# A change to a kernel

A Trainium2 kernel in raw Bass. Each change is traced through the code before it is run; then its result is given, and at the end why.

## The inputs

From the reference program:

~~~python
D_MODEL = 1024
BATCH = 1
SEQ = 256
DEPTH = 2
D_FF = 2816
EPS = 1e-6
NSA_HEADS = 8
NSA_KV_GROUPS = 2
HEAD_DIM = 64
NSA_WIDTH = NSA_HEADS * HEAD_DIM
KV_WIDTH = NSA_KV_GROUPS * HEAD_DIM
CMP_BLOCK = 32
CMP_STRIDE = 16
CMP_HIDDEN = 128
SLC_BLOCK = 64
RATIO = SLC_BLOCK // CMP_STRIDE
SLC_TOP_N = 16
WINDOW = 512
Q_BLOCK = 128
FORCE_BONUS = 1e4
CONV_WIDTH = 512
CONV_K = 3
IN_SIZES = (NSA_WIDTH, 3 * NSA_HEADS, KV_WIDTH, KV_WIDTH, KV_WIDTH, KV_WIDTH,
            KV_WIDTH, KV_WIDTH, CONV_WIDTH, CONV_WIDTH, CONV_WIDTH)
IN_COLS = sum(IN_SIZES)
IN_SPLITS = tuple(int(s) for s in np.cumsum(IN_SIZES)[:-1])
MIX_OUT = NSA_WIDTH + CONV_WIDTH
RWKV_HEAD = 64
RWKV_HEADS = D_MODEL // RWKV_HEAD
DECAY_LORA = 64
AAA_LORA = 64
GATE_LORA = 128
LNX_EPS = 64e-5
DEPTH_2 = 1
MEM_LEN = 256
SSD_HEADS = 16
SSD_HEAD_DIM = 64
SSD_INNER = SSD_HEADS * SSD_HEAD_DIM
SSD_GROUPS = 4
SSD_STATE = 128
SSD_CONV = 4
SSD_CHUNK = 128
ATT_HEADS = 16
ATT_HEAD_DIM = 64
KV_RANK = 256
def setup_inputs(seed=0):
    out = dict(first_inputs(seed))
    for name, value in second_inputs(seed + 1).items():
        if name != "x":
            out[name + "_2"] = value
    for name, value in third_inputs(seed + 2).items():
        if name != "x":
            out[name + "_3"] = value
    return out
def setup_inputs(seed=0):
    import zlib
    import numpy as np
    out = dict(_drawn_inputs(seed))
    spreads = {}
    factors = {'gla_b_gate_3': 3.42, 'gla_norm_3': 35.028, 'kv_norm_3': 23.006, 'swa_sinks_3': 64.0}
    for name, (base, spread) in spreads.items():
        noise = np.random.default_rng([zlib.crc32(name.encode()), seed]).standard_normal(out[name].shape)
        drawn = base * np.exp(spread * noise) if base else spread * noise
        out[name] = __import__('jax').numpy.asarray(drawn.astype(out[name].dtype))
    for name, factor in factors.items():
        out[name] = (out[name] * factor).astype(out[name].dtype)
    return out
~~~

## The kernel

This version passes the check below. Parts that the changes do not touch are left out, as marked.

~~~python
import itertools
from contextlib import ExitStack
import numpy as np
import concourse.bass as bass
from concourse import mybir
P = 128
D = 1024
FF = 2816
NF = FF // P
T1 = 256
T3 = 272
NPAR = 2
# ... lines 13 to 30 left out
COLS, NCOL = table(
# ... lines 32 to 34 left out
    + [(f"ln{i}_{s}_2", 8) for i in range(1, 5) for s in "gb"]
    + [("conv_w_2", 64), ("conv_b_2", 16), ("d_skip_2c", 8), ("ssd_norm_w_2", 8), ("kv_norm_w_2", 2)]
    + [("norm_gains_3", 96), ("kv_norm_3", 8), ("gla_b_gate_3", 4), ("gla_norm_3", 2)])
ROWS, NROW = table([("dt_bias_2", 16), ("a_log_2", 16), ("d_skip_2", 16), ("swa_sinks_3", 16)])
NEAR = 257
CSTS, NCST = table([
    ("ident", 128), ("ones", 128), ("half", 1), ("alibi", 512), ("alibi_cmp", 32), ("m64", 256), ("suf64", 128),
    ("chunk", 2), ("level", 320), ("mask64", 128), ("id64", 64), ("nlow", 64), ("nup", 64), ("tri128", 128), ("suf128", 128), ("swa", 288), ("swab", 128), ("cos", 272), ("sin", 272), ("turn", 128),
    ("reset", 272)])
def constants():
    c = np.zeros((P, NCST), np.float32)
# ... lines 46 to 51 left out
    put("ident", np.eye(P))
# ... lines 53 to 94 left out
def bc(ap, *shape):
    full = list(ap.shape) + list(shape)
    for _ in shape:
# ... lines 98 to 107 left out
class Line:
# ... lines 109 to 135 left out
    def mm(self, o, a, b, first=True, final=True, loose=False):
        return self.e.matmul(o, a, b, start=first, stop=final, skip_group_check=loose)
    def mm3(self, o, a, b, first=True, final=True, loose=False):
        self.mm(o, a[0], b[0], first, False, loose)
        self.mm(o, a[0], b[1], False, False, loose)
        return self.mm(o, a[1], b[0], False, final, loose)
    def tr(self, o, a, ident):
        return self.e.transpose(o, a, ident)
def p3(ap, k):
    return ap.rearrange("p (k t) -> p k t", k=k)
class Weights:
    def __init__(self, K):
        self.K, self.units = K, []
        self.raw, at = K.place("raw", NRAW * UNIT)
        self.lo_ = K.alias("lo", at, NRAW * UNIT)
        self.hi_, _ = K.place("hi", NHI * UNIT, F32R)
# ... lines 152 to 154 left out
        self.his, self.before, self.last = [], [], {}
    def add(self, *aps, spare=None, at=()):
        first, at = len(self.units), list(at)
        for i, ap in enumerate(aps):
            w, key = first + i, self.nring % NHI
# ... lines 160 to 168 left out
        return first
# ... lines 170 to 205 left out
            pe.wait_ge(self.cvp, w // 3 + 1)
        else:
            pe.wait_ge(self.cvl, w - w // 3 + 1)
    def used(self, w):
        return self.done, w + 1
class K:
    def __init__(self, nc, ctx, d, out):
        self.nc, self.ctx, self.d, self.out = nc, ctx, d, out
        self.sems, self.count, self.owns, self.nown = {}, {}, [], 0
        self.mem = self.hybrid = None
# ... lines 216 to 223 stand in the diff
        l, at = self.place("hT_lo", 8 * T3)
        self.Lf, self.L = p3(l[:, :], 8), p3(self.alias("hl", at, 8 * T3)[:, :], 8)
        self.HL = (self.H, self.L)
        self.yT = p3(self.place("yT", 8 * T3)[0][:, :], 8)
        self.sq_, at = self.place("sq", 8 * T3)
        self.sq, self.sqR = p3(self.sq_[:, :], 8), p3(self.alias("sqr", at, 8 * T3)[:, :], 8)
        self.rstd = p3(self.place("rstd", 3 * T3)[0][:, :], 3)
        self.tmp = p3(self.place("tmp", 4 * T3)[0][:, :], 4)
        self.small, _ = self.place("small", 464)
        self.NA = (nc.sbuf_usable_end - self.at) // 4 // 16 * 16
        self.A, self.Aat = self.place("arena", self.NA)
# ... lines 235 to 240 stand in the diff
        return self.nc.alloc_sbuf_tensor_at(name, [P, n], dt, offset=at), at
    def alias(self, name, at, n, dt=F32R):
        return self.nc.alloc_sbuf_tensor_at(name, [P, n], dt, offset=at)
    def over(self, name, start, k, T):
        return p3(self.alias(name, self.Aat + 4 * start, k * T)[:, :], k)
    def carve(self, start=0):
        pos = self.pos = [start]
        def buf(n, *shape):
            v = self.A[:, pos[0]:pos[0] + n]
            pos[0] += n
# ... lines 251 to 271 left out
    def c(self, name, j=None, w=128):
        at, n = CSTS[name]
        if j is None:
            return self.cst[:, at:at + n]
        return self.cst[:, at + j * w:at + (j + 1) * w]
    def col(self, name, j):
        at = COLS[name][0] + j
        return self.cols[:, at:at + 1]
    def row(self, name):
        at, n = ROWS[name]
        return self.rows[:, at:at + n]
def tiles(T):
    return ((0, 0, P), (1, P, P)) + (((2, T1, T3 - T1),) if T == T3 else ())
class Enter:
    def __init__(self, K):
        self.K = K
# ... lines 288 to 290 left out
    def sp(self, sp):
        K, W = self.K, self.K.W
        W.load(sp, 0, 1)
        sp.e.dma_start(K.cols[:, 0:8], K.d["cols"][:, 0:8]).then_inc(self.cg, 16)
# ... lines 295 to 298 left out
        sp.e.dma_start(K.cst[:, 0:NEAR], K.d["cst"][:, 0:NEAR]).then_inc(self.cl, 16)
        sp.e.dma_start(K.cols[:, 8:], K.d["cols"][:, 8:]).then_inc(self.cl, 16)
# ... lines 301 to 305 left out
    def all(self, e):
        e.wait_ge(*self.gains())
        e.wait_ge(*self.loaded())
    def tables(self, pool):
        K, late = self.K, self.asked
# ... lines 311 to 313 left out
        pool.e.dma_start(K.cst[:, NEAR:NCST], K.d["cst"][:, NEAR:NCST]).then_inc(self.c2, 16)
        pool.e.dma_start(K.rows[:, :], K.d["rows"].broadcast_to([P, NROW])).then_inc(self.c2, 16)
    def have(self, e):
        e.wait_ge(self.c2, 32)
# ... lines 318 to 327 left out
        self.K, self.prev, self.ol = K, prev, K.sem("out")
# ... lines 329 to 343 left out
class Norm:
    def __init__(self, K, T, mult, add, bank, sq=None):
        self.K, self.T, self.mult, self.add, self.bank = K, T, mult, add, bank
        self.sq = K.sq if sq is None else sq
# ... lines 348 to 350 left out
        self.out = K.ps[bank + 1][:, 0:T]
    def sums(self, pe, parts, first=True, final=True):
        K, ps = self.K, self.K.ps[self.bank]
        last = len(parts) - 1
        for i, (k, ready) in enumerate(parts):
            pe.wait_ge(*ready)
            for m, c, n in tiles(self.T):
                t = pe.mm(ps[0:n, m:m + 1], self.sq[:, k, c:c + n], K.ones[:, 0:1], first and i == 0 and m == 0,
                          final and i == last, True)
        if final:
            t.then_inc(self.sum.h, 1)
    def variance(self, dve, over=None, then=None):
        ps = self.K.ps[self.bank]
# ... lines 364 to 381 left out
    def spread(self, pe):
        K = self.K
        pe.wait_ge(*self.rs(0))
        for m, c, n in tiles(self.T):
            t = pe.mm(self.out[:, c:c + n], self.r[0:n, m:m + 1].broadcast_to([n, P]), K.ident[0:n, 0:n])
        t.then_inc(self.spr.h, 1)
class RmsExit:
    BANK = 6
    def __init__(self, K, T, down, gain, j, half, over=None, sq=None):
        self.K, self.T, self.down, self.over = K, T, down, over
        self.sq = K.sq if sq is None else sq
        self.gain = lambda k: K.col(gain, j * 8 + k)
        f = 4.0 if half else 1.0
        self.norm = Norm(K, T, f / D, f * 1e-6, self.BANK, self.sq)
        self.y, self.ysq, self.pr, self.xu = [K.sig(*a) for a in (("y", 8), ("ysq", 8), ("pair", 3), ("xu", 8))]
        down.early = self.early
    def early(self, pe, n):
        if n == 6:
            pe.wait_ge(*self.y(0))
            self.norm.sums(pe, [(0, self.pr(0))], True, False)
# ... lines 402 to 409 stand in the diff
            act.wait_ge(*self.down.bank(n))
            act.act(self.sq[:, n, 0:T], self.down.ps(n)[:, 0:T], ACT.Square).then_inc(self.ysq.h, 1)
            if n in (1, 4):
                self.K.W.hi(act, self.down.upto(4 + n // 4))
    def dve(self, dve):
        K, T = self.K, self.T
        for n in range(8):
            if n == 6:
                self.norm.variance(dve, self.over)
            dve.wait_ge(*self.ysq(n))
            dve.cp(K.yT[:, n, 0:T], self.down.ps(n)[:, 0:T]).then_inc(self.y.h, 1)
            if n in (1, 3, 5):
                k = n - 1
                dve.tt(self.sq[:, k, 0:T], self.sq[:, k, 0:T], self.sq[:, k + 1, 0:T], ALU.add).then_inc(self.pr.h, 1)
# ... lines 424 to 433 left out
        K, T = self.K, self.T
# ... lines 435 to 441 left out
class LayerExit:
    def __init__(self, K, T, down, n, half):
        self.K, self.T, self.down, self.n = K, T, down, n
        self.f = 2.0 if half else 1.0
        self.norm = Norm(K, T, 1.0 / D, self.f * self.f * 1e-5, 6)
        self.y, self.mn, self.yc, self.ysq, self.pr = [
            K.sig(*a) for a in (("y", 8), ("mean", 1), ("yc", 8), ("ysq", 8), ("pair", 3))]
        self.yn, self.xa = K.sig("yn", 8), K.sig("xa", 8)
        self.mean = down.ps(2)
    def means(self, pe):
        K, T = self.K, self.T
        pe.wait_ge(*self.y(2))
        for k in range(8):
            pe.wait_ge(*self.y(k))
            t = pe.mm(self.mean[:, 0:T], K.ones, K.yT[:, k, 0:T], k == 0, k == 7)
        t.then_inc(self.mn.h, 1)
# ... lines 458 to 466 stand in the diff
        for k in range(8):
            act.wait_ge(*self.yc(k))
            act.act(K.sq[:, k, 0:T], K.yT[:, k, 0:T], ACT.Square).then_inc(self.ysq.h, 1)
    def dve(self, dve):
        K, T = self.K, self.T
        for n in range(8):
            dve.wait_ge(*self.down.bank(n))
            dve.stt(K.yT[:, n, 0:T], K.xT[:, n, 0:T], ALPHA * self.f, self.down.ps(n)[:, 0:T],
                    ALU.mult, ALU.add).then_inc(self.y.h, 1)
            if n in (2, 4):
# ... lines 477 to 479 left out
        for k in range(8):
            y = K.yT[:, k, 0:T]
            dve.stt(y, self.mean[:, 0:T], -1.0 / D, y, ALU.mult, ALU.add).then_inc(self.yc.h, 1)
            if k in (3, 5, 7):
                i = k - 3
                dve.wait_ge(*self.ysq(i + 1))
                dve.tt(K.sq[:, i, 0:T], K.sq[:, i, 0:T], K.sq[:, i + 1, 0:T], ALU.add).then_inc(self.pr.h, 1)
# ... lines 487 to 493 left out
        K, T = self.K, self.T
# ... lines 495 to 498 left out
        K, T = self.K, self.T
# ... lines 500 to 504 left out
class Lazy:
    def __init__(self, K, T, prev, gain, j, kept=True, led=False, bank=4):
        self.K, self.T, self.prev, self.led = K, T, prev, led
        self.lead = None
        self.gain = lambda k: K.col(gain, j * 8 + k)
        self.hh, self.hl, self.sq, self.pr = [K.sig(*a) for a in (("hh", 8), ("hl", 8), ("sq", 8), ("pair", 4))]
        if kept:
            self.rs = K.sig("rstd", 1)
        self.norm = Norm(K, T, 1.0 / D, 1e-6, bank)
        self.start = isinstance(prev, Enter)
        self.var, self.after = K.small[:, 0:3], 4e-6
    def act(self, act):
        K, T = self.K, self.T
        if self.start:
            act.wait_ge(*K.enter.gains())
# ... lines 520 to 522 left out
            K.enter.all(act)
# ... lines 524 to 535 left out
    def square(self, act, k):
        act.act(self.K.sq[:, k, 0:self.T], self.K.xT[:, k, 0:self.T], ACT.Square).then_inc(self.sq.h, 1)
    def dve(self, dve):
        K, T = self.K, self.T
        if self.start:
            dve.wait_ge(*K.enter.gains())
# ... lines 542 to 548 left out
        if self.start:
            K.W.lo(dve, 4)
            K.enter.all(dve)
# ... lines 552 to 554 left out
        K, T = self.K, self.T
        dve.stt(K.L[:, k, 0:T], K.xT[:, k, 0:T], self.gain(k), K.H[:, k, 0:T].bitcast(F32),
                ALU.mult, ALU.subtract).then_inc(self.hl.h, 1)
    def variance(self, dve):
        K, T = self.K, self.T
        for k in (0, 2, 4, 6):
            dve.wait_ge(*self.sq(k + 1))
            dve.tt(K.sq[:, k, 0:T], K.sq[:, k, 0:T], K.sq[:, k + 1, 0:T], ALU.add).then_inc(self.pr.h, 1)
        self.norm.variance(dve, then=(self.var, self.after))
# ... lines 564 to 572 left out
        self.K, self.T, self.prev, self.lead = K, T, lead, lead
        self.gain = lambda k: K.col(gain, j * 8 + k)
        self.hh, self.hl, self.rs = [K.sig(*a) for a in (("hh", 8), ("hl", 8), ("rstd", 1))]
        self.norm, self.start = lead.entry.norm, False
# ... lines 577 to 593 left out
        self.K, self.T, self.prev = K, T, prev
        self.hh, self.hl = K.sig("hh", 8), K.sig("hl", 8)
    def act(self, act):
        K, T = self.K, self.T
# ... lines 598 to 604 left out
        K, T = self.K, self.T
# ... lines 606 to 612 left out
            dve.tt(K.L[:, k, 0:T], K.xT[:, k, 0:T], K.H[:, k, 0:T].bitcast(F32),
                   ALU.subtract).then_inc(self.hl.h, 1)
    def pool(self, pool):
        self.prev.upd_pool(pool)
class Full:
    def __init__(self, K, T, prev, gain, j=0, parts=True):
        self.K, self.T, self.prev, self.parts = K, T, prev, parts
        self.gain = lambda k: K.col(gain, j * 8 + k)
        self.sq, self.wh = K.sig("sq", 8), K.sig("whole", 8)
        if parts:
# ... lines 623 to 630 stand in the diff
            self.prev.upd_act(act, k)
            act.wait_ge(*self.prev.x(k))
            act.act(K.sq[:, k, 0:T], K.xT[:, k, 0:T], ACT.Square).then_inc(self.sq.h, 1)
        for k in range(8 * self.parts):
            act.wait_ge(*self.wh(k))
            act.act(K.H[:, k, 0:T], K.sq[:, k, 0:T], ACT.Copy).then_inc(self.hh.h, 1)
    def dve(self, dve):
        K, T = self.K, self.T
        for k in range(8):
            self.prev.upd_dve(dve, k)
        self.norm.variance(dve)
        dve.wait_ge(*self.norm.spr(0))
        for k in range(9):
            if k < 8:
                dve.wait_ge(*self.prev.x(k))
                dve.stt(K.sq[:, k, 0:T], K.xT[:, k, 0:T], self.gain(k), self.norm.out,
                        ALU.mult, ALU.mult).then_inc(self.wh.h, 1)
            if k and self.parts:
                dve.wait_ge(*self.hh(k - 1))
                dve.tt(K.L[:, k - 1, 0:T], K.sq[:, k - 1, 0:T], K.H[:, k - 1, 0:T].bitcast(F32),
# ... lines 651 to 654 left out
class Down:
    BANKS = (6, 7, 0, 1, 2, 3, 4, 5)
    def __init__(self, K, T, name, src, nk, ready, free=None, spare=()):
        self.K, self.T, self.src, self.nk, self.ready, self.free = K, T, src, nk, ready, free
        self.u = K.W.add(*[K.d[name][j] for j in range(nk)], spare=spare, at=range(nk - len(spare), nk))
        self.after = self.u + nk
# ... lines 661 to 668 left out
    def bank(self, n):
        return self.fin(n) if n < 7 else self.K.W.used(self.u + self.nk - 1)
    def pe(self, pe):
        K, T, nk = self.K, self.T, self.nk
# ... lines 673 to 698 left out
class Ffn:
    def __init__(self, K, T, wg, wu, wd, entry, exit_):
        self.K, self.T, self.entry = K, T, entry
# ... lines 702 to 713 left out
    def firsts(self, pe, u, banks):
        K, T = self.K, self.T
        for k in range(8):
            pe.wait_ge(*self.entry.hh(k))
            for i, bank in enumerate(banks):
                K.W.need(pe, u + i)
                hi, lo = K.W.col(u + i, k)
                pe.mm(bank[:, 0:T], hi, K.H[:, k, 0:T], k == 0, False)
                pe.mm(bank[:, 0:T], lo, K.H[:, k, 0:T], False, False)
            pe.wait_ge(*self.entry.hl(k))
            for i, bank in enumerate(banks):
                t = pe.mm(bank[:, 0:T], K.W.col(u + i, k)[0], K.L[:, k, 0:T], False, k == 7)
# ... lines 726 to 728 left out
        K, T = self.K, self.T
# ... lines 730 to 733 left out
    def pe(self, pe):
        K, T = self.K, self.T
# ... lines 736 to 747 left out
        if start:
            K.enter.all(pe)
        if self.lazy and not lead:
            self.entry.norm.sums(pe, [(2 * i, self.entry.pr(i)) for i in range(4)])
# ... lines 752 to 769 left out
        K, T, W, u = self.K, self.T, self.K.W, self.u
# ... lines 771 to 794 left out
        K, T, W, u = self.K, self.T, self.K.W, self.u
# ... lines 796 to 818 left out
    def pool(self, pool):
        K, W, u = self.K, self.K.W, self.u
        self.entry.pool(pool)
        W.lo_pool(pool, u + 8)
        if u == 0:
            K.enter.all(pool)
        if self.lazy:
            self.entry.root(pool)
        for j in range(NF):
            W.lo_pool(pool, u + max(2 * j + 7, 9))
            if j == 2 and u == 0:
                K.enter.tables(pool)
# ... lines 831 to 841 left out
class Param:
    def __init__(self, K, slot, *loads):
        self.K, self.slot, self.loads = K, slot, loads
        self.name = f"par{slot}"
        K.count[self.name] = K.count.get(self.name, 0) + 16 * len(loads)
        self.v = K.count[self.name]
    def view(self, i=0):
        off, w, p0, p1, _ = self.loads[i]
        return self.K.par[p0:p1, self.slot * SLOT + off:self.slot * SLOT + off + w]
    def load(self, pool):
        for i, (_, _, _, _, src) in enumerate(self.loads):
            pool.e.dma_start(self.view(i), src).then_inc(self.K.sem(self.name), 16)
    def have(self):
        return self.K.sem(self.name), self.v
class Mixer:
    def lin(self, pe, u, ps, src, T, ready=None):
# ... lines 858 to 864 left out
    def first(self, pe, u, banks, src, T, high, low):
        W = self.K.W
        for k in range(8):
            pe.wait_ge(*high(k))
            for i, bank in enumerate(banks):
                W.need(pe, u + i)
                for j, w in enumerate(W.col(u + i, k)):
                    pe.mm(bank[:, 0:T], w, src[0][:, k, 0:T], k == j == 0, False)
            pe.wait_ge(*low(k))
            for i, bank in enumerate(banks):
                t = pe.mm(bank[:, 0:T], W.col(u + i, k)[0], src[1][:, k, 0:T], False, k == 7)
                if k == 7:
                    t.then_inc(W.done, 1)
class Nsa(Mixer):
    def __init__(self, K, entry, exit_):
        K.begin()
        self.K, self.entry = K, entry
# ... lines 882 to 886 left out
        self.kp = [buf(2 * T1, 2, T1) for _ in range(2)]
# ... lines 888 to 894 left out
        spare = [K.alias(f"nsas{i}", K.Aat + 4 * (K.pos[0] + UNIT * i), UNIT)[:, :] for i in range(3)]
# ... lines 896 to 910 left out
        self.sc, self.mx, self.ex, self.pr, self.tr, self.pta, self.pv, self.oh, self.ol = [
# ... lines 912 to 917 left out
    def bank(self, j):
        return self.K.ps[j % 4]
    def pe(self, pe):
        K, W, ps, ev = self.K, self.K.W, self.K.ps, self.ev
        src = K.HL
        self.entry.pe(pe)
        self.first(pe, self.u, ps[0:4], src, T1, self.entry.hh, self.entry.hl)
        wg = p3(self.pg.view(), 8)
        pe.wait_ge(*self.pg.have())
        for m in range(2):
            for k in range(8):
                t = pe.mm(ps[4][:, m * 24:m * 24 + 24], K.sq[:, k, m * P:(m + 1) * P], wg[:, k, :], k == 0, k == 7)
        t.then_inc(self.gt.h, 1)
        for j in range(4, 20):
            pe.wait_ge(*ev(j - 4))
            self.lin(pe, self.u + j, self.bank(j), src, T1)
# ... lines 934 to 961 left out
    def hidden(self, pe, s):
        w1 = self.pw[s].view().rearrange("p (j n) -> p j n", j=16)
        pe.wait_ge(*self.pw[s].have())
# ... lines 965 to 970 left out
    def compressed(self, pe, s):
        K = self.K
        w2 = K.cols[:, NCOL:NCOL + P]
# ... lines 974 to 981 left out
        K, m, u = self.K, w // 4, w % 4
# ... lines 983 to 997 left out
        K = self.K
# ... lines 999 to 1008 left out
    def few_turn(self, pe):
        pe.wait_ge(*self.fp(0))
        for i in range(4):
            for h in range(4):
                t = pe.tr(self.few_bank(i)[0:15, h * P:(h + 1) * P], self.S3[:, i // 2, i % 2 * 4 + h, 0:15],
                          self.K.ident)
# ... lines 1015 to 1017 left out
    def turn(self, pe, w):
        K, m, u = self.K, w // 4, w % 4
        pe.wait_ge(*self.pr(w))
# ... lines 1021 to 1024 left out
        for r in range(2):
            h, b = 2 * u + r, K.ps[5 + r]
            for x in range(2):
                for c in range(m + 1):
                    at = (x * (m + 1) + c) * P
                    t = pe.tr(b[:, at:at + P], self.S[:, h, x, c * P:(c + 1) * P], K.ident)
        t.then_inc(self.tr.h, 1)
    def values(self, pe, w):
        K, m, u = self.K, w // 4, w % 4
# ... lines 1034 to 1048 left out
    def act(self, act):
        K, W, ps, ev = self.K, self.K.W, self.K.ps, self.ev
        self.entry.act(act)
        for j in range(22):
            act.wait_ge(*W.used(self.u + j))
            p = self.bank(j)
            if j < 4:
                act.act(self.qT[:, j, :], p[:, 0:T1], ACT.Copy, scale=0.125).then_inc(ev.h(j), 1)
            elif j in (6, 7):
                for i in range(2):
                    rows, k = p[64 * i:64 * i + 64, 0:T1], self.kD[("ks", "kw")[j - 6]]
                    act.act(k[0:64, i, :], rows, ACT.Copy)
                    t = act.act(k[64:128, i, :], rows, ACT.Copy)
# ... lines 1062 to 1120 left out
    def dve(self, dve):
        K, W, ps, ev = self.K, self.K.W, self.K.ps, self.ev
        self.entry.dve(dve)
        K.enter.have(dve)
        dve.mark(dve.e.memset(self.z[:, :, 0:2], 0.0))
        dve.wait_ge(*self.gt(0))
        for j in range(22):
            dve.wait_ge(*W.used(self.u + j))
            p = self.bank(j)
            if j in (4, 5):
                k = self.kp[j - 4]
                for i in range(2):
                    rows = p[64 * i:64 * i + 64, :]
                    dve.cp(k[0:64, i, 0:T1], rows[:, 0:T1])
                    t = dve.cp(k[64:128, i, 0:T1 - 1], rows[:, 1:T1])
# ... lines 1136 to 1168 left out
    def blocks(self, dve, s):
        K = self.K
# ... lines 1171 to 1173 left out
        for x in range(2):
            t = dve.tt(self.E[:, s, 8 * x:8 * x + 8], kv4[:, 0:16:2, :, x:x + 15],
                       bc(K.cols[:, pe_at + 8 * x:pe_at + 8 * x + 8], 2, 15), ALU.add)
        t.then_inc(self.cE.h, 1)
    def keep(self, dve, s):
        K = self.K
# ... lines 1180 to 1188 left out
        K, z, t = self.K, self.z, self.K.tmp[:, c, 0:T1]
# ... lines 1190 to 1207 left out
        K = self.K
# ... lines 1209 to 1234 left out
    def rowmax(self, dve, w):
        K, m, u = self.K, w // 4, w % 4
        nk = P * (m + 1)
        mx, _ = self.st[u]
# ... lines 1239 to 1249 left out
    def probs(self, dve, w):
        m, u = w // 4, w % 4
        nk = P * (m + 1)
        _, den = self.st[u]
# ... lines 1254 to 1264 left out
        t.then_inc(self.pr.h, 1)
    def pool(self, pool):
        W = self.K.W
        pool.wait_ge(*self.K.enter.loaded())
        self.K.enter.tables(pool)
# ... lines 1270 to 1280 left out
class Rwkv(Mixer):
    C0 = float(np.exp(np.float64(-0.5)))
    EVERY, HOPS, NB, NS = 5, 23, 8, 5
    def __init__(self, K, entry, exit_):
        K.begin()
        self.K, self.entry = K, entry
# ... lines 1287 to 1302 left out
        hf, lf, y, sq, tmp = [flat(v) for v in (K.Hf, K.Lf, K.yT, K.sq, K.tmp)]
# ... lines 1304 to 1307 left out
        self.T = [s[:, 1536:2048].rearrange("p (i x c) -> p i x c", i=2, x=4) for s in slots]
        self.ex = [v[:, 0:1024].rearrange("p (i c) -> p i c", i=4) for v in (y, sq)]
        self.vec = [v[:, 1024:2048].rearrange("p (i c) -> p i c", i=4) for v in (y, sq)]
# ... lines 1311 to 1330 left out
        names = ("p0", "ex", "vd", "vp", "t0", "ara", "bkd", "s0", "m4", "l0", "tm", "tt", "gt", "ge", "mv", "y0",
                 "ysq", "yvar", "ypow", "y1", "y2")
# ... lines 1333 to 1339 left out
        spare = [K.alias(f"rws{i}", K.Aat + 4 * (2048 + UNIT * i), UNIT)[:, :] for i in range(3)]
# ... lines 1341 to 1346 left out
    def reg(self, buf, i):
        m, _, cs = self.at(i)
# ... lines 1349 to 1369 left out
    def project(self, pe, n, banks, more=None):
        K, W = self.K, self.K.W
        x = self.xm[n]
        for q in range(8):
# ... lines 1374 to 1384 left out
            if more:
                more(q)
    def projected(self, n, b):
        return self.pd(3 * n + b) if b < 3 else self.K.W.used(self.u + 8 * n + 7)
    def pe(self, pe):
        K, ps = self.K, self.K.ps
# ... lines 1391 to 1393 left out
        pe.wait_ge(*self.p1.have())
# ... lines 1395 to 1403 left out
        pe.wait_ge(*self.p2.have())
# ... lines 1405 to 1424 left out
    def pe_hop(self, pe, i, s):
        K, ps = self.K, self.K.ps
# ... lines 1427 to 1444 left out
        elif s == 1:
            pe.wait_ge(*self.vd(i))
            for x in range(4):
                for u in range(2):
                    at = x % 2 * 256 + u * P
                    t = pe.tr(ps[x // 2][:, at:at + P], self.vec[ln][:, x, u * P:(u + 1) * P], K.ident)
# ... lines 1451 to 1462 left out
        elif s == 3:
# ... lines 1464 to 1469 left out
            if i == 0:
                pe.wait_ge(*self.pg.have())
# ... lines 1472 to 1534 left out
        elif s == 22 and m:
            b = self.Sb(i, 0)
            pe.wait_ge(*self.y2(i))
            for q in range(2):
                for mm in range(2):
                    at = (2 * q + mm) * P
                    t = pe.tr(b[:, at:at + P], self.r[:, mm, (2 * hg + q) * P:(2 * hg + q + 1) * P], K.ident)
# ... lines 1542 to 1610 left out
        K, ps, C0 = self.K, self.K.ps, self.C0
# ... lines 1612 to 1653 left out
    def dve(self, dve):
        K, W, T = self.K, self.K.W, T1
        self.entry.dve(dve)
        K.enter.have(dve)
        h, xx = K.sq, K.yT
# ... lines 1659 to 1691 left out
    def mix_part(self, dve, n):
        K, q = self.K, n % 8
        dve.stt(K.tmp[:, q % 4, 0:T1], K.yT[:, q, 0:T1], K.col("l1_mu", (2, 0, 3)[n // 8] * 8 + q), K.sq[:, q, 0:T1],
# ... lines 1695 to 1698 left out
        K, q = self.K, n % 8
# ... lines 1700 to 1708 left out
    def keys(self, dve):
# ... lines 1710 to 1716 left out
        dve.wait_ge(*self.pk.have())
# ... lines 1718 to 1744 left out
        K, ps = self.K, self.K.ps
        m, hg, cs = self.at(i)
        ln, sl = i % 2, i % self.NS
        T, M4 = self.T[sl], self.M4[sl]
# ... lines 1749 to 1836 left out
    def pool(self, pool):
        W = self.K.W
        pool.wait_ge(*self.K.enter.loaded())
        self.K.enter.tables(pool)
        self.K.enter.have(pool)
# ... lines 1842 to 1858 left out
    def pool_hop(self, pool, i, s):
        K = self.K
# ... lines 1861 to 1863 left out
        if s == 0:
# ... lines 1865 to 1878 left out
            if i < 2:
                pool.turn()
                pool.wait_ge(*self.pg.have())
# ... lines 1882 to 1888 left out
        elif s == 20:
# ... lines 1890 to 1894 left out
            pool.wait_ge(*self.pn.have())
# ... lines 1896 to 1908 left out
class Hybrid(Mixer):
    def __init__(self, K, entry, exit_):
        K.begin()
        K.hybrid = self
        self.K, self.entry = K, entry
        d, sg = K.d, K.own
        self.pt = Param(K, 0, (0, 256, 0, P, d["tokw"]), (256, 512, 0, P, d["kidx"]))
        cols = [("xbc", 16), ("z_2", 8), ("g_ssd", 8), ("ckv", 2), ("qidx", 8)]
        self.u = K.W.add(*[d[n][j] for n, c in cols for j in range(c)])
# ... lines 1918 to 1970 left out
        self.s1, self.mx, self.ex, self.pr, self.tr, self.pta, self.pv, self.oh, self.ol = [
# ... lines 1972 to 1974 left out
        self.mm, self.ma, self.mh, self.ml = [sg("hy_" + x, 8) for x in ("mm", "ma", "mh", "ml")]
        spare = [K.alias(f"hys{i}", K.Aat + 4 * (a3 + 2048 + UNIT * i), UNIT)[:, :] for i in range(3)]
# ... lines 1977 to 1981 left out
    def bank(self, j):
# ... lines 1983 to 1985 left out
    def pe(self, pe):
        K, W, ps, ev = self.K, self.K.W, self.K.ps, self.ev
        self.first(pe, self.u, ps[0:4], K.HL, T1, self.entry.hh, self.entry.hl)
        tw, kw = [p3(self.pt.view(i), 8) for i in range(2)]
        pe.wait_ge(*self.pt.have())
# ... lines 1991 to 1997 left out
        for j in range(4, 42):
            pe.wait_ge(*ev(j - (4 if j < 16 else 2)))
            self.lin(pe, self.u + j, self.bank(j), K.HL, T1)
# ... lines 2001 to 2056 left out
    def cumulate(self, pe):
        K, ps = self.K, self.K.ps
        pe.wait_ge(*self.avd(0))
        K.enter.have(pe)
# ... lines 2061 to 2063 left out
    def turn_x(self, pe, i):
# ... lines 2065 to 2070 left out
        for q in range(4):
            pe.wait_ge(*self.sx(4 * hf + q))
            t = pe.tr(self.K.ps[2 + i][:, q * P:(q + 1) * P], self.xs[:, 4 * hf + q, m * P:(m + 1) * P], self.K.ident)
        t.then_inc(self.xtr.h, 1)
    def turn_b(self, pe):
        pe.wait_ge(*self.t0(0))
        for q in range(4):
            pe.wait_ge(*self.sx(8 + q))
            t = pe.tr(self.K.ps[6][:, q * P:(q + 1) * P], self.BC[:, q, 0:P], self.K.ident)
# ... lines 2080 to 2091 left out
    def group(self, pe, n):
        m, gr = n // 4, n % 4
        tc = slice(m * P, (m + 1) * P)
        G, L, _ = self.gbanks(n)
# ... lines 2096 to 2123 left out
    def y_sums(self, pe):
        K = self.K
        for j in range(8):
            pe.wait_ge(*self.yq(j))
            for m in range(2):
                at = 2 * (j // 2) + m
                t = pe.mm(K.ps[2][:, at:at + 1], K.sq[:, j, m * P:(m + 1) * P], K.ones[:, 0:1],
                          j == 0 and m == 0, j == 7, True)
        t.then_inc(self.ysum.h, 1)
    def y_spread(self, pe):
        K = self.K
        pe.wait_ge(*self.yw(0))
        for b in range(2):
            for x in range(4):
                t = pe.mm(K.ps[3 + b][:, x * P:(x + 1) * P],
                          self.nr[:, 4 * b + x:4 * b + x + 1].broadcast_to([P, P]), K.ident)
            t.then_inc(self.ysp.h, 1)
    def c_sums(self, pe):
        K = self.K
# ... lines 2143 to 2156 left out
        W, ps = self.K.W, self.K.ps
# ... lines 2158 to 2173 left out
        W, ps = self.K.W, self.K.ps
# ... lines 2175 to 2190 left out
        K, m, u = self.K, w // 8, w % 8
# ... lines 2192 to 2200 left out
    def turn(self, pe, w):
        K, m, u = self.K, w // 8, w % 8
        pe.wait_ge(*self.pr(w))
# ... lines 2204 to 2207 left out
        for r in range(2):
            for c in range(m + 1):
                at = (r * (m + 1) + c) * P
                t = pe.tr(K.ps[4 + w % 2][:, at:at + P], self.S[:, w % 4, r, c * P:(c + 1) * P], K.ident)
        t.then_inc(self.tr.h, 1)
    def values(self, pe, w):
        K, m, u = self.K, w // 8, w % 8
# ... lines 2215 to 2225 left out
    def act(self, act):
        K, W, ps, ev = self.K, self.K.W, self.K.ps, self.ev
# ... lines 2228 to 2231 left out
        for j in range(43):
            if j < 42:
                if not 32 <= j < 34:
                    act.wait_ge(*W.used(self.u + j))
                    p = self.bank(j)[:, 0:T1]
# ... lines 2237 to 2255 left out
            if j == 2:
# ... lines 2257 to 2262 left out
                K.enter.have(act)
# ... lines 2264 to 2282 left out
            if 29 < j < 34:
                for q in (2 * (j - 30), 2 * (j - 30) + 1):
                    act.wait_ge(*self.yz(q))
                    act.act(K.sq[:, q, 0:T1], self.yss[:, q, :], ACT.Square).then_inc(self.yq.h, 1)
# ... lines 2287 to 2363 left out
    def dve(self, dve):
        K, W, ps, ev = self.K, self.K.W, self.K.ps, self.ev
        self.entry.dve(dve)
        K.enter.have(dve)
        self.steps(dve)
        dve.mark(dve.e.memset(self.uu[:, :, 0:3], 0.0))
        for j in range(43):
# ... lines 2371 to 2374 left out
            elif 32 <= j < 34:
                dve.wait_ge(*W.used(self.u + j))
                dve.cp(self.cT[:, j - 32, :], self.bank(j)[:, 0:T1]).then_inc(ev.h(j), 1)
# ... lines 2378 to 2456 left out
        for k in range(8):
            dve.wait_ge(*self.dssd.bank(k))
# ... lines 2459 to 2482 left out
        for k in range(9):
            if k < 8:
                dve.wait_ge(*self.datt.bank(k))
# ... lines 2486 to 2503 left out
        K = self.K
# ... lines 2505 to 2518 left out
        K, u, v = self.K, self.uu[:, j % 4, :], self.K.tmp[:, j % 4, 0:T1]
# ... lines 2520 to 2526 left out
    def decay(self, dve, n):
        K, m, gr = self.K, n // 4, n % 4
        G, L, _ = self.gbanks(n)
# ... lines 2530 to 2551 left out
        K = self.K
# ... lines 2553 to 2580 left out
    def rowmax(self, dve, w):
        K, m, u = self.K, w // 8, w % 8
        nk = P * (m + 1)
        mx, _ = self.st[w % 4]
        S = self.S[:, w % 4, :, 0:nk]
# ... lines 2586 to 2595 left out
    def probs(self, dve, w):
        nk = P * (w // 8 + 1)
        _, den = self.st[w % 4]
# ... lines 2599 to 2604 left out
        t.then_inc(self.pr.h, 1)
    def pool(self, pool):
        K, W = self.K, self.K.W
        pool.wait_ge(*K.enter.loaded())
        K.enter.tables(pool)
# ... lines 2610 to 2635 left out
class Mem(Mixer):
    def __init__(self, K, entry, exit_):
        K.begin()
        self.K, self.entry = K, entry
# ... lines 2640 to 2646 left out
        spare = [K.alias(f"mes{i}", K.Aat + 4 * (10240 + UNIT * i), UNIT)[:, :] for i in range(3)]
# ... lines 2648 to 2654 left out
        self.sc, self.mx, self.ex, self.pr, self.tr, self.pta, self.pv, self.oh, self.ol = [
# ... lines 2656 to 2659 left out
    def bank(self, j):
        return self.K.ps[2 + j % 4 if j < 8 else j % 2]
    def pe(self, pe):
        K, W, ps, ev = self.K, self.K.W, self.K.ps, self.ev
# ... lines 2664 to 2709 left out
    def turn(self, pe, w):
        pe.wait_ge(*self.pr(w))
# ... lines 2712 to 2727 left out
        K, W, ps, ev = self.K, self.K.W, self.K.ps, self.ev
# ... lines 2729 to 2763 left out
        K, W, ps = self.K, self.K.W, self.K.ps
# ... lines 2765 to 2794 left out
    def early_act(self, act):
        act.wait_ge(*self.pm.have())
# ... lines 2797 to 2799 left out
    def early_dve(self, dve):
        mem = p3(self.pm.view(), 8)
        dve.wait_ge(*self.pm.have())
# ... lines 2803 to 2806 left out
    def rowmax(self, dve, w):
        mx, _ = self.st[w]
        dve.wait_ge(*self.sc(w))
        dve.redneg(mx, self.K.ps[2 + w % 2][:, 0:T1], ALU.max).then_inc(self.mx.h, 1)
    def probs(self, dve, w):
        _, den = self.st[w]
# ... lines 2813 to 2816 left out
        dve.ts(s, s, den, None, ALU.mult).then_inc(self.pr.h, 1)
    def pool(self, pool):
        K, W = self.K, self.K.W
        pool.wait_ge(*K.enter.loaded())
# ... lines 2821 to 2830 left out
class Enter3:
    def __init__(self, K, prev):
        self.K, self.prev = K, prev
        self.pm = Param(K, 0, (0, P, 0, P, K.d["meta_tokens_3"]))
        self.mc = K.sig("metac", 1)
        K.T = T3
# ... lines 2837 to 2845 left out
    def dve(self, dve):
        K = self.K
        dve.wait_ge(*self.pm.have())
        dve.cp(K.xT[:, :, T1:T3], p3(self.pm.view(), 8)).then_inc(self.mc.h, 1)
    def pool(self, pool):
        pool.wait_ge(*self.K.enter.loaded())
# ... lines 2852 to 2865 left out
class Gla(Mixer):
# ... lines 2867 to 2870 left out
        self.K, self.entry = K, entry
        d, sg, T = K.d, K.own, T3
# ... lines 2873 to 2900 left out
    def pe(self, pe):
        K, ps, ev, T = self.K, self.K.ps, self.ev, T3
# ... lines 2903 to 2905 left out
        pe.wait_ge(*self.pl.have())
# ... lines 2907 to 2939 left out
        K = self.K
# ... lines 2941 to 2948 left out
        K = self.K
# ... lines 2950 to 2990 left out
    def sums(self, pe, h):
        K = self.K
        pe.wait_ge(*self.oq(h))
        pe.wait_ge(*(self.ov(h - 1) if h else self.ac(3)))
        for i in range(2):
            for m, c, n in TILES:
                t = pe.mm(K.ps[2][0:n, 384 + m:385 + m], self.o2[:, i, c:c + n], K.ones[:, 0:1],
                          i == 0 and m == 0, i == 1, True)
        t.then_inc(self.osm.h, 1)
    def spread(self, pe, h):
        K = self.K
# ... lines 3002 to 3008 left out
        K, W, ps, ev, T = self.K, self.K.W, self.K.ps, self.ev, T3
# ... lines 3010 to 3066 left out
    def part(self, act, h):
# ... lines 3068 to 3070 left out
        K, W, ps, ev, T = self.K, self.K.W, self.K.ps, self.ev, T3
# ... lines 3072 to 3168 left out
        K, T = self.K, T3
# ... lines 3170 to 3180 left out
    def pool(self, pool):
        K, W = self.K, self.K.W
        pool.wait_ge(*K.enter.loaded())
# ... lines 3184 to 3205 left out
class Rope:
    def __init__(self, K, n, name, sig):
        self.K = K
        self.qs, self.rm, self.t1, self.t2 = [sig(name + "_" + s, n) for s in ("in", "rot", "cos", "sin")]
    def pe(self, pe, j, src, bank):
        pe.wait_ge(*self.qs(j))
        pe.mm(bank[:, 0:T3], self.K.c("turn"), src).then_inc(self.rm.h, 1)
# ... lines 3213 to 3215 left out
    def dve(self, dve, j, t2, bank, sin):
        dve.wait_ge(*self.rm(j))
        dve.tt(t2, bank[:, 0:T3], sin, ALU.mult).then_inc(self.t2.h, 1)
# ... lines 3219 to 3223 left out
        self.K, self.entry, self.exit = K, entry, self
        T = T3
# ... lines 3226 to 3238 left out
        K, W, T = self.K, self.K.W, T3
# ... lines 3240 to 3258 left out
        K = self.K
# ... lines 3260 to 3276 left out
        K, r = self.K, self.entry.norm.r
# ... lines 3278 to 3287 left out
        K, ps = self.K, self.K.ps
# ... lines 3289 to 3301 left out
        K, W = self.K, self.K.W
# ... lines 3303 to 3322 left out
class Swa(Mixer):
# ... lines 3324 to 3326 left out
        self.K, self.entry = K, entry
        sg, T = K.own, T3
# ... lines 3329 to 3347 left out
        self.sc, self.mx, self.ex, self.pr, self.tr, self.pta, self.pv, self.oh, self.ol = [
            K.sig(x, 16) for x in ("scores", "rowmax", "exps", "probs", "turned", "pta", "pv", "oh", "ol")]
# ... lines 3350 to 3361 left out
        K, ps, T = self.K, self.K.ps, T3
# ... lines 3363 to 3398 left out
        K = self.K
# ... lines 3400 to 3410 left out
        K = self.K
# ... lines 3412 to 3416 left out
        K = self.K
# ... lines 3418 to 3437 left out
    def turn(self, pe, w):
        b = self.K.ps[4]
        pe.wait_ge(*self.pr(w))
# ... lines 3441 to 3472 left out
        K, W, ps, T = self.K, self.K.W, self.K.ps, T3
# ... lines 3474 to 3507 left out
    def query(self, act, j, bank):
# ... lines 3509 to 3511 left out
        act.act(self.qs[:, j % 4, :], bank[:, 0:T3], ACT.Copy, scale=0.125).then_inc(self.rope.qs.h, 1)
# ... lines 3513 to 3521 left out
        K, W, ps, T = self.K, self.K.W, self.K.ps, T3
# ... lines 3523 to 3570 left out
    def rowmax(self, dve, w):
        K, m = self.K, w % 2
        mx, _ = self.st[w]
        S = self.row(w)
# ... lines 3575 to 3585 left out
    def probs(self, dve, w):
        _, den = self.st[w]
# ... lines 3588 to 3591 left out
        dve.tt(s, s, bc(den, 144), ALU.mult).then_inc(self.pr.h, 1)
    def meta_max(self, dve):
        K = self.K
        mx, _, e = self.st2
# ... lines 3596 to 3605 left out
    def meta_probs(self, dve):
        _, den, e = self.st2
# ... lines 3608 to 3616 left out
    def pool(self, pool):
        K, W = self.K, self.K.W
# ... lines 3619 to 3623 left out
        rows = self.S[:, 0:16 * 304].rearrange("p (u m c) -> p m u c", m=2, c=304)
# ... lines 3625 to 3647 left out
    K.enter = made[0]
    K.T = T1
    def exit_of(stage):
        return stage.exit if isinstance(stage, (Ffn, Mixer)) else stage
    def rms(gain, j, half, scaled, sq=None):
# ... lines 3653 to 3687 left out
def program(nc, arrays, stages):
    d = {n: nc.dram_tensor("in_" + n, a.shape, F32, kind="ExternalInput").ap() for n, a in arrays.items()}
    out = nc.dram_tensor("out_0", (D // P, P, T1), F32, kind="ExternalOutput").ap()
    with ExitStack() as ctx:
# ... lines 3692 to 3704 left out
        def _(_):
# ... lines 3706 to 3708 left out
        def _(_):
# ... lines 3710 to 3714 left out
        def _(_):
# ... lines 3716 to 3720 left out
        def _(_):
# ... lines 3722 to 3726 left out
        def _(_):
# ... lines 3728 to 3740 left out
def layout(v):
    d = {"x": tiled(v["x"][0]), "cst": constants(), "meta_tokens_3": tiled(v["meta_tokens_3"])}
    cols = np.zeros((P, NCOL + P), np.float32)
# ... lines 3744 to 3766 left out
    part = lambda i: w[:, c[i]:c[i + 1]]
# ... lines 3768 to 3784 left out
    part = lambda i: w[:, c[i]:c[i + 1]]
# ... lines 3786 to 3817 left out
~~~

## The check

Each version is built for the chip and then run in the instruction-level simulator with its race detector on. The run must end, and the outputs must be finite and agree with the reference within bounds. A version can fail by a data race, a semaphore race, a deadlock, NaN or inf, wrong values, a read of memory that it has not written, or a refusal by the build. The simulator fills memory that was never written with NaN and refuses most reads of bytes that still belong to an earlier tile.

## Change 1, to the kernel above

~~~diff
--- before.py
+++ after.py
@@ -216,8 +216,8 @@
         self.at = (nc.sbuf_base + 63) // 64 * 64
         self.W = Weights(self)
         self.par, _ = self.place("par", NPAR * SLOT)
-        self.cst, self.cols, self.rows = [self.place(n, w)[0] for n, w in
-                                          (("cst", NCST), ("cols", NCOL + P), ("rows", NROW))]
+        self.cst, at_cst = self.place("cst", NCST)
+        self.cols, self.rows = [self.place(n, w)[0] for n, w in (("cols", NCOL + P), ("rows", NROW))]
         self.xT = p3(self.place("xT", 8 * T3)[0][:, :], 8)
         h, at = self.place("hT_hi", 8 * T3)
         self.Hf, self.H = p3(h[:, :], 8), p3(self.alias("hh", at, 8 * T3)[:, :], 8)
@@ -235,6 +235,12 @@
         self.banks = ctx.enter_context(nc.psum_tensor("ps", [P, 8, 512], F32))
         self.ps = [self.banks[:, i, :] for i in range(8)]
         self.ident, self.ones = self.c("ident"), self.c("ones")
+        self.still = self.alias("still", at_cst, T1)
+    def hold(self, pe, bank, n):
+        self.enter.all(pe)
+        self.enter.have(pe)
+        for _ in range(n):
+            pe.mm(self.ps[bank][:, 0:T1], self.still[:, 0:P], self.still[:, :])
     def place(self, name, n, dt=F32):
         at = self.at
         self.at += (4 * n + 63) // 64 * 64
@@ -402,8 +408,13 @@
         if n == 7:
             self.norm.sums(pe, [(2, self.pr(1))], False, False)
     def pe(self, pe):
-        self.norm.sums(pe, [(4, self.pr(2)), (6, self.ysq(6)), (7, self.ysq(7))], False, True)
+        K, more = self.K, self.T == T3
+        self.norm.sums(pe, [(4, self.pr(2))], False, False)
+        K.hold(pe, 3, 3)
+        self.norm.sums(pe, [(6, self.ysq(6)), (7, self.ysq(7))], False, True)
+        K.hold(pe, 3, 12 if more else 8)
         self.norm.spread(pe)
+        K.hold(pe, 3, 10)
     def act(self, act):
         K, T = self.K, self.T
         for n in range(8):
@@ -458,9 +469,15 @@
     def squares(self):
         return [(2 * i, self.pr(i)) for i in range(3)] + [(k, self.ysq(k)) for k in (6, 7)]
     def pe(self, pe):
+        K = self.K
         self.means(pe)
-        self.norm.sums(pe, self.squares())
+        K.hold(pe, 3, 12)
+        for part, first, final, n in ((0, True, False, 3), (1, False, False, 3), (2, False, False, 3), (3, False, False, 0),
+                                      (4, False, True, 7)):
+            self.norm.sums(pe, self.squares()[part:part + 1], first, final)
+            K.hold(pe, 3, n)
         self.norm.spread(pe)
+        K.hold(pe, 3, 12)
     def act(self, act):
         K, T = self.K, self.T
         K.W.hi(act, self.down.upto(5))
@@ -623,8 +640,11 @@
             self.hh, self.hl = K.sig("hh", 8), K.sig("hl", 8)
         self.norm = Norm(K, T, 1.0 / D, 1e-6, 4)
     def pe(self, pe):
-        self.norm.sums(pe, [(k, self.sq(k)) for k in range(8)])
+        for k in range(8):
+            self.norm.sums(pe, [(k, self.sq(k))], k == 0, k == 7)
+            self.K.hold(pe, 3, 7 if k == 7 else 3 if self.T == T1 else 1)
         self.norm.spread(pe)
+        self.K.hold(pe, 3, 7)
     def act(self, act):
         K, T = self.K, self.T
         for k in range(8):
~~~

### Trace

1. The diff, hunk by hunk.
- `K.__init__` splits the placement of `cst` from `cols` and `rows`, and keeps `at_cst`.
- `self.still` is an F32R view, 256 columns wide, at the address of `cst`. `hold` waits on `enter.all` and `enter.have`, then issues `n` matmuls into `ps[bank][:, 0:T1]` without an increment.
- `RmsExit.pe` splits its last three sums and adds holds of 3, 8 or 12, and 10 on bank 3.
- `LayerExit.pe` splits five sums and adds holds of 12, 3, 3, 3, 0, 7 and 12 on bank 3.
- `Full.pe` sums one column block at a time, with holds of 3 or 1, then 7, then 7 on bank 3.

2. Placement. Before, the list placed `cst`, then `cols`, then `rows`. After, `self.place("cst", NCST)` runs first and the other two follow in the same order. Every address stays. `place` returns `(tensor, at)`, so `at_cst` is a byte offset, as `alias` needs. No bytes are added.

3. Who writes `still`? It covers columns 0 to 255 of `cst`: `ident` is 0:128 and `ones` is 128:256. With `NEAR = 257`, the DMA `K.cst[:, 0:NEAR]` with `cl` += 16 writes all of them. `hold` calls `enter.all(pe)`, which waits on `gains()` and `loaded()`. The body of `loaded` is left out, but `Ffn.pe` uses the same `K.enter.all(pe)` before the sums read `K.ones`, which lies in that DMA. The bytes are written before the read. The second DMA, `cst[:, NEAR:NCST]`, starts at column 257 and misses the view. The values are 0 and 1, so nothing non-finite appears.

4. Are the operands legal? Stationary `still[:, 0:P]` is [128, 128], moving `still[:, :]` is [128, 256], and both are F32R in SBUF. The output is fp32, 256 columns, 1 KiB, inside one 2 KiB bank. The Trainium skill's PSUM page limits a matmul to one bank of 512 fp32, so this fits. The bytes are written by a DMA as F32 rather than by a compute instruction in F32R; the Trainium skill does not say whether the build objects. The other F32R operands whose writer is printed, `K.H` and `K.L`, come from ACT and DVE writes. This point stays a residual doubt.

5. Does `enter.have(pe)` hang? It waits `c2 >= 32`, posted by `tables` on Pool. In the first `Ffn`, Pool calls `K.enter.tables(pool)` at `j == 2` with `u == 0`. Its waits before that are on weight units, on the loads that `K.enter.all(pool)` covers and on the root, which belongs to the body of the Ffn. The first exit's PE code comes after all `NF = 22` blocks, so Pool does not depend on a PE instruction behind this wait. The semaphore only rises, and later waits on it are already met. No cycle is visible.

6. Flags in `RmsExit`. Early calls at n = 6 and 7 open bank 6 with `first=True` on block 0 and continue with block 2. Then block 4 with `False, False`, hold, blocks 6 and 7 with `False, True`. In `sums`, start needs `first and i == 0 and m == 0`, so it stays with the first early call. Stop and `sum` += 1 occur only with `final`. One increment, as before. The hold starts a group in bank 3, and `first_mm` clears only that bank's bits, so the open sums in bank 6 survive.

7. Flags in `LayerExit`. `squares()` gives (0, pr0), (2, pr1), (4, pr2), (6, ysq6), (7, ysq7). Part 0 passes True/False, parts 1 to 3 False/False, part 4 False/True. Since i is 0 in every call, `first` alone limits the start to part 0, and `i == last` holds with last = 0, so `final` limits the increment to part 4. Same sums, same order, `hold(.., 0)` issues only waits.

8. Flags in `Full`. k = 0 passes True/False, k = 3 False/False, k = 7 False/True. One start, one increment, bank 4. With T3 the third tile m = 2 still accumulates. Bank 3 is separate from the spread output in bank 5.

9. Is bank 3 still being read at the first `RmsExit` hold? `BANKS = (6, 7, 0, 1, 2, 3, 4, 5)` puts n = 5 in bank 3. ACT reads it in the Square that posts `ysq(5)`; DVE waits on that, copies `down.ps(5)` to `yT`, then issues the add on `sq[4]`, posting `pr(2)`. The sums call on block 4 waits `pr(2)` before the hold. The PSUM page describes VectorE's queue as a strict FIFO, and `sq[4] + sq[5]` comes after the bank 3 copy. So both readers are behind it. Blocks 6 and 7 live in banks 4 and 5, which hold does not touch.

10. The same for `LayerExit`. `means` waits `y(k)` for k = 0 to 7 before its last matmul. `y(5)` is posted by the very `stt` that reads bank 3. ACT does not read the banks here: its squares read `yT`. DVE then reads `mean` in bank 0, and norm uses 6 and 7. No collision with bank 3.

11. `Full`: the first hold follows `sq(0)`, which ACT posts after `prev.x(0)`. The previous exit has by then passed its normalisation, which needs all eight banks consumed. Its remaining reads are of `norm.out` in bank 7. Some `prev` bodies, `Enter3` among them, are left out, but their inputs come from such an exit.

12. Can a later stage hold live data in bank 3 across an exit? `Mem.bank` uses `2 + j % 4` for j < 8, so j = 1 and 5 land in bank 3, and memory projections do not depend on x. If they were issued before an exit's holds with evacuation unfinished, there would be a race. The class `Mem` is a separate stage and `Mem.pe` is left out. Banks 2 to 5 also avoid exit banks 0, 6 and 7. The order lines are not shown, so this is not settled in full.

13. After the last hold, the next stage's PE writes to bank 3 follow on the same queue, and the tensor page states that matmuls complete in program order. A reader waits on a semaphore of a later matmul, so the hold is complete then. The hold's own results are read by nobody.

14. Weighing: sums, flags and increments are unchanged, and the constants are loaded before use. The riskiest new access is the write of bank 3 in `RmsExit`, closed by the wait on `pr(2)`. What remains is the hidden use of bank 3 in `Mem` or `Hybrid` exits (a race), then a build rule on F32R operands. The forecast is that the version should pass.

Verdict before the run: it passes the check (chance of passing: 80 in 100).

### Result

The version read memory that it had not written, or went out of bounds.

~~~text
RuntimeError: Attempt to read data for sbuf tensor still_68 (id: 25) accessed memory that's potentially conflicting with
  - cst_53 (line 247, 
~~~

## Trying a fix

The message refuses a read through `still_68` (id 25) because its bytes conflict with `cst_53`; line 247, the `return` in `place`, belongs to `cst_53`, and the text is cut there. Change 1's `self.still = self.alias("still", at_cst, T1)` allocates a second tensor over columns 0 to 255 of `cst`. The DMA of `K.cst[:, 0:NEAR]` writes columns 0 to 256 under the name `cst`; no printed line writes under `still`. `hold` then reads both operands through `still`, so step 3 proved arrival of the bytes, but not under that name. The repair must read them through their owner. A slice of `cst` does so without copy or space. It is F32, as in `means`, and avoids step 4's doubt about F32R. No other hold operand needs mending.

~~~diff
--- before.py
+++ after.py
@@ -236,5 +236,5 @@
         self.ps = [self.banks[:, i, :] for i in range(8)]
         self.ident, self.ones = self.c("ident"), self.c("ones")
-        self.still = self.alias("still", at_cst, T1)
+        self.still = self.cst[:, 0:T1]
     def hold(self, pe, bank, n):
         self.enter.all(pe)
~~~

Both operands of `hold` now belong to the tensor that the DMA wrote, after the same waits. `means` already multiplies F32 constants by 256 F32 columns, so 128 by 256 is legal, and the output still fills half of bank 3. No space or semaphore is added, though F32 may change the holds' duration. The first refusal may have hidden a bank 3 race with a left-out stage; the printed waits make that unlikely. Chance of passing: 83 in 100.

The patched version passed the check.

The run confirms that `hold` may read `cst` through its own slice, under unchanged waits and counts; it was not run on a chip. The patch only quiets the check: `hold` reads the same bytes at the same address after the same waits. It gives up the F32R operands, and `at_cst` is left unused. Name and dtype change together, so the pass alone does not separate them; the message, which names two conflicting tensors, points to the name. "must read them through their owner" is too strong: a write made through `still` could also serve the reads in `hold`, though the reads of the same columns through `cst` would then need a fresh look.

## Why change 1 failed

The rule comes from the message and the stated check: for most reads, the matmuls of `hold` among them, bytes must be read under the tensor that last wrote them, not merely at an address already filled. Before the change, the printed reads of these columns went through slices of `cst`, such as `K.ident` and `K.ones`. By the printed code only the checker objects: both names give the same address, `hold` waits first (on counts from `gains` and `loaded`, whose bodies are left out), and no printed line reads the product.

The trace in hindsight. Step 3 fell short. It said "The bytes are written before the read." That settles address and time but not the name. By contrast, the printed code writes `K.H` by ACT and reads it in matmuls as `K.H`, so writer and reader share a name. Step 4 saw that the bytes are written by DMA as F32, but asked only about dtype.

Step 14 carries the gap on. It counts the constants as loaded before use and names the write of bank 3 as the riskiest new access; the access that was refused is the read through `still`.

To carry over. When a change adds an alias over a live buffer in order to read it, see that the last write of those bytes before each read is made through that alias, or read through the tensor that was written; for most reads a write through the other name, even at the same address and properly waited for, does not satisfy this simulator.
